# A change to a kernel

A Trainium2 kernel in raw Bass. Each change is traced through the code before it is run; then its result is given, and at the end why.

## The inputs

From the reference program:

~~~python
D_MODEL = 1024
BATCH = 1
SEQ = 256
DEPTH = 2
D_CONV = D_MODEL // 2
D_POOL = D_MODEL // 2
CONV_K = 31
POOL_WINDOWS = (2, 4, 8, 16)
N_POOL_GROUPS = len(POOL_WINDOWS)
POOL_GROUP = D_POOL // N_POOL_GROUPS
POOL_OUT_GROUP = D_MODEL // N_POOL_GROUPS
N_BRANCHES = 2
D_IN = 2 * D_CONV + D_POOL + N_BRANCHES * D_MODEL
N_EXPERT_GROUPS = 4
EXPERTS_PER_GROUP = 8
N_EXPERTS = N_EXPERT_GROUPS * EXPERTS_PER_GROUP
TOP_K = 2
D_EXPERT = D_MODEL // 4
N_MOD = 6
EPS = 1e-6
HEAD_DIM = 64
N_HEADS = D_MODEL // HEAD_DIM
SWA_Q_HEADS = N_HEADS // 2
SWA_KV_HEADS = max(1, SWA_Q_HEADS // 4)
MOBA_HEADS = N_HEADS - SWA_Q_HEADS
SWA_WIDTH = SWA_Q_HEADS * HEAD_DIM
SWA_KV_WIDTH = SWA_KV_HEADS * HEAD_DIM
MOBA_WIDTH = MOBA_HEADS * HEAD_DIM
MIX_WIDTH = SWA_WIDTH + MOBA_WIDTH
IN_COLS = SWA_WIDTH + 2 * SWA_KV_WIDTH + 3 * MOBA_WIDTH
SWA_WINDOW = 128
SWA_BLOCK = 128
MOBA_BLOCK = 256
MOBA_TOPK = 3
MOBA_Q_CHUNK = 128
T5_BUCKETS = 32
T5_MAX_DIST = 128
N_MOD_2 = 9
def setup_inputs(seed=0):
    out = dict(first_inputs(seed))
    for name, value in second_inputs(seed + 1).items():
        if name != "x":
            out[name + "_2"] = value
    return out
def setup_inputs(seed=0):
    import zlib
    import numpy as np
    out = dict(_drawn_inputs(seed))
    spreads = {}
    factors = {'conv_b': 4.547,
     'conv_ln_g': 3.743,
     'conv_ln_b': 7.085,
     'b_conv_out': 5.677,
     'b_router_group': 27.118,
     'b_router_expert': 6.597,
     'mix_b_in_2': 5.396,
     'attn_sinks_2': 4.4,
     'group_gain_2': 7.184,
     'ada_b_2': 2.836}
    for name, (base, spread) in spreads.items():
        noise = np.random.default_rng([zlib.crc32(name.encode()), seed]).standard_normal(out[name].shape)
        drawn = base * np.exp(spread * noise) if base else spread * noise
        out[name] = __import__('jax').numpy.asarray(drawn.astype(out[name].dtype))
    for name, factor in factors.items():
        out[name] = (out[name] * factor).astype(out[name].dtype)
    return out
~~~

## The kernel

This version passes the check below. Parts that the changes do not touch are left out, as marked.

~~~python
# ... lines 1 to 3 stand in the diff
import concourse.bass as bass
from concourse import mybir
F32 = mybir.dt.float32
F32R = mybir.dt.float32r
ALU = mybir.AluOpType
ACT = mybir.ActivationFunctionType
X = mybir.AxisListType.X
P = 128
T = 256
D = 1024
KD = D // P
# ... lines 15 to 20 stand in the diff
PAD = TAPS - 1
WINDOWS = (2, 4, 8, 16)
UPAD = 16
GRP = 4
EPG = 8
NE = GRP * EPG
NL = GRP + NE
HD = 64
NH = 16
# ... lines 30 to 34 left out
UNITS_FF = 2816 // 256
RING = 4
BUF = 3 * KD * 256
COLS = 768
AC = COLS // P
ARENA = 10560
WINDOWS_MAX = T // P
SLOTS = GRP * P
AHEAD = 3
# ... lines 44 to 51 left out
ADA_2 = [None] * AHEAD + [5 + 2 * i for i in range(9)]
# ... lines 53 to 60 left out
PIECES_FF = 6 * UNITS_FF
# ... lines 62 to 68 left out
ROWS_1 = dict(norm1=(0, 8), ada=(8, 48), conv_b=(56, 4), ln_g=(60, 4), ln_b=(64, 4), out_b=(68, 8),
# ... lines 70 to 73 left out
ROWS_3 = dict(q=(0, 4), k=(4, 1), qb=(5, 4), kb=(9, 4), gain=(13, 8))
NR_3 = 21
ROW_LOADS = 9
# ... lines 77 to 83 stand in the diff
def build(nc, a, out, scratch):
    with ExitStack() as ctx:
        def sb(name, shape):
            return ctx.enter_context(nc.sbuf_tensor(name, shape, F32))
# ... lines 88 to 95 left out
        tA = arena[:, ARENA + KD * T:].rearrange("p (k t) -> p k t", k=KD)
# ... lines 97 to 102 left out
        rstd = std
        ident = sb("ident", [P, P])
        ones = sb("ones", [P, P])
        eps = sb("eps", [P, 1])
# ... lines 107 to 109 left out
        mod = sb("mod", [P, 72])
        gs = sb("gs", [P, KD])
        cvec = sb("cvec", [P, 2 * KD])
        fvec = sb("fvec", [P, KD])
        wr = sb("wr", [P, KD, NL])
# ... lines 115 to 119 left out
        before = sb("before", [P, P])
        ahead = sb("ahead", [P, AHEAD * AC])
        cnext = sb("cnext", [P, KD])
# ... lines 123 to 128 stand in the diff
        hsp = nc.alloc_sbuf_tensor_at("hsp", [P, 2, KD, T], F32R, offset=at)
        at += 4 * 2 * KD * T
# ... lines 131 to 138 left out
        ga, at = carve(0, KD, T)
        gb, at = carve(at, KD, T)
        vpad, at = carve(at, KC, PAD + T)
        cv, at = carve(at, KC, T)
        sg, at = carve(at, KC, T)
        upad, at = carve(at, KC, UPAD + T)
        w1, at = carve(at, KC, UPAD + T)
        w2, at = carve(at, KC, UPAD + T)
        assert at <= ARENA
        hg, at = carve(0, WINDOWS_MAX, KD * SLOTS)
# ... lines 149 to 151 left out
        yg, at = carve(at, WINDOWS_MAX, D)
        gselT, at = carve(at, WINDOWS_MAX, GRP * T)
        gselT = gselT.rearrange("p w (g t) -> p w g t", g=GRP)
        actT, at = carve(at, 2, WINDOWS_MAX * 2 * P)
# ... lines 156 to 169 left out
        qa, at = carve(0, 4, T)
        ka, at = carve(at, 1, T)
        va, at = carve(at, TH, P)
        qb, at = carve(at, 4, T)
        kb, at = carve(at, 4, T)
        vb, at = carve(at, TH, 2 * T)
        yT, at = carve(at, KD, T)
        sc, at = carve(at, 4, 384)
        pr, at = carve(at, 4, 384)
        pt, at = carve(at, 2, 384)
# ... lines 180 to 188 left out
        S = Named(**{n: s for n, s in zip(NAMES, cleared)})
        act_own, dve_own, pool_own, pe_own = cleared[-4:]
        block = ctx.enter_context(nc.Block())
        class Own:
# ... lines 193 to 197 left out
            def wait(self):
                self.eng.wait_ge(self.s, self.n)
            def link(self, ins):
                self(ins)
                self.wait()
        def turn(blk, l, unit):
            return l * ((UNITS_1, UNITS_2)[blk] // RING) + (0, L * UNITS_1 // RING)[blk] + unit // RING
        def wait_landed(eng, blk, l, unit, extra=0, parts=(0, 1)):
            for part in parts:
                eng.wait_ge(landed[unit % RING][part], (turn(blk, l, unit) + extra + 1) * (32, 16)[part])
        def release(eng, unit, parts=(0, 1)):
            for part in parts:
                eng.sem_inc(free[unit % RING][part], 1)
        def units_in(u):
            return u - 1 if u >= AHEAD else 1
        def boundary(eng, own, n, clears=False):
            eng.drain().then_inc(arrived, 1)
            if clears:
                eng.wait_ge(arrived, (n + 1) * 4)
                eng.sem_inc(all_in, 1)
                first, last = cleared[0].num, cleared[-1].num
# ... lines 219 to 223 left out
        def w3(unit):
            return ring[:, unit % RING, :].rearrange("p (g k n) -> p g k n", g=3, k=KD)
# ... lines 226 to 252 left out
        def row(v, blk_rows, name, i=0, n=1):
            at = blk_rows[name][0] + i
            return v[:, at:at + n]
        vA, vB = vec[:, 0, :], vec[:, 1, :]
        @block.sync
        def _(sp):
# ... lines 259 to 269 left out
            def ada_unit(blk, l, w, u, extra=0, col=None):
                unit = (ADA_1, ADA_2)[blk][u]
                acquire(blk, l, unit, extra)
                ada_columns(unit, w, l, slice(u * COLS, (u + 1) * COLS) if col is None else bass.ds(col, COLS))
# ... lines 274 to 288 left out
            def group_unit(blk, l, unit, w, groups):
# ... lines 290 to 292 left out
                for g, col in enumerate(groups):
                    cols = slice(col * 256, (col + 1) * 256)
                    last = g == len(groups) - 1
                    parts = ((0, KD),) if not last or len(groups) == 3 else (
# ... lines 297 to 450 left out
        def _(pe):
            own = Own(pe, pe_own)
            mm = nc.tensor.matmul
            def project(dst, wk, rhs, n=KD):
                for k in range(n):
                    last = mm(dst, wk(k), rhs(k), start=(k == 0), stop=(k == n - 1))
# ... lines 457 to 469 stand in the diff
                for c in range(AC):
                    last = mm(ps[:, bank, col + c:col + c + 1], acc[:, slot, c * P:(c + 1) * P], ones[:, 0:1],
                              start=True, stop=True)
                last.then_inc(S.ada_sum, 1)
# ... lines 474 to 478 left out
            def thrice(dst, slot, n, w, v_hi, v_lo, start, stop):
                hi, lo = (w(split_part(slot, part, n)) for part in range(2))
# ... lines 481 to 483 left out
            def gate_up(at, count, ready=None):
                for q in range(4):
# ... lines 486 to 495 left out
                    last.then_inc(S.wused, 1)
            def down(at, count, slot, first, final):
                for c in range(2):
                    pe.wait_ge(S.wlo, count + c + 1)
                    for d in range(KD):
                        last = thrice(ps[:, 4 + d // 2, d % 2 * T:(d % 2 + 1) * T], (at + c) % SPLITS, 4 + c,
# ... lines 502 to 507 stand in the diff
                release(pe, unit)
            def experts(l, nw):
                def up(e, j0, j1):
                    unit = EXPERT_1[e]
                    if j0 == 0:
                        if nw == 2:
                            wait_landed(pe, 0, l, unit, parts=(0,))
# ... lines 515 to 518 left out
                    for j in range(j0, j1):
# ... lines 520 to 522 left out
                        for k in (2 * j, 2 * j + 1):
                            if nw == 1:
                                hi, lo = (hsg[:, part, k, g * P:(g + 1) * P] for part in range(2))
# ... lines 526 to 536 left out
                def turn_act(e):
# ... lines 538 to 542 left out
                    for w in range(nw):
                        src = act_1[:, e % 2, :] if nw == 1 else act[:, e % 2, w, :]
# ... lines 545 to 548 left out
                def down_slots(e):
# ... lines 550 to 555 left out
                    first, final = e % EPG == 0, e % EPG == EPG - 1
                    for c in range(2):
                        p = down_piece(e, c)
                        if nw == 1:
                            pe.wait_ge(S.wlo, p + 1)
                            hi, lo = (act_r[:, e % 2, part, c * P:(c + 1) * P] for part in range(2))
# ... lines 562 to 575 left out
                def scatter(g):
# ... lines 577 to 579 left out
                    for p in range(4):
                        if 4 * g + p >= 2:
                            pe.wait_ge(S.xs, 4 * g + p - 1)
                        bank = 6 + p % 2 if nw == 1 else 3 - p % 2
# ... lines 584 to 631 left out
            with pe.Fori(0, L) as l:
# ... lines 633 to 638 left out
                for i in range(14):
# ... lines 640 to 655 left out
                    for c in range(2):
# ... lines 657 to 660 left out
                        else:
                            last = project(ps[:, i % 4, c * T:(c + 1) * T],
                                           lambda k: w3(unit)[:, g, k, c * P:(c + 1) * P], hk)
                    last.then_inc(S.proj, 1)
# ... lines 665 to 676 stand in the diff
                        last.then_inc(S.ln2, 1)
# ... lines 678 to 712 left out
                        ada_later(5)
# ... lines 714 to 724 stand in the diff
                        at = hf * D + k * P
# ... lines 726 to 778 left out
            with pe.Fori(0, L) as l:
                sum_squares(0)
                pe.wait_ge(rows_in, (l + L + 1) * (16 * ROW_LOADS))
                vectors(NR_2, NR_3)
# ... lines 783 to 790 stand in the diff
                    if f:
                        pe.wait_ge(S.prod, base)
                    gate_up(0, pb, KD * f)
# ... lines 794 to 802 stand in the diff
                            gate_up(10 + 6 * j, i * 24 + pb + 10 + 6 * j)
                            dn(1 + j, 14 + 6 * j, i * 24 + pb + 14 + 6 * j, i * 4 + base + j + 2)
                            if f == 0:
                                pe.wait_ge(S.ada_mod, i * 4 + j + units_in(2))
# ... lines 807 to 824 stand in the diff
                        for c in range(2):
                            last = project(ps[:, bank, c * T:(c + 1) * T],
                                           lambda k: w3(unit)[:, g, k, c * P:(c + 1) * P], hk)
                        last.then_inc(S.mm, 1)
                    m0, m1, m2 = MIX_2
                    wait_landed(pe, 1, l, m0)
                    for b in range(2):
# ... lines 832 to 837 stand in the diff
                    project(ps[:, 2, 0:T], lambda k: w3(m0)[:, 2, k, 0:P], hk)
                    for hf in range(TH):
                        last = project(ps[:, 2, T + hf * P:T + (hf + 1) * P],
# ... lines 841 to 855 left out
                    for hf in range(TH):
                        evicted(S.qk, 4 + hf)
                        project(ps[:, 3 * (1 - hf), :], lambda k: h[:, k, hf * P:(hf + 1) * P],
# ... lines 859 to 864 stand in the diff
                            return qa[r:r + HD, i % 4, :], ka[r:r + HD, 0, :], lambda b: va[:, b, r:r + HD]
# ... lines 866 to 870 left out
                    for i in range(NH + 3):
                        if i < NH:
                            q, k, _ = head(i)
                            if i >= 2:
                                pe.wait_ge(S.sc, i - 1)
                            mm(ps[:, 4 + i % 2, 0:T], q[:, P:T], k, start=True, stop=True)
                            mm(ps[:, 4 + i % 2, T:384], q[:, 0:P], k[:, 0:P], start=True, stop=True).then_inc(S.S, 1)
# ... lines 878 to 883 stand in the diff
                                last = pe.transpose(ps[:, 6 + t % 2, n * P:(n + 1) * P], pr[:, t % 4, at:at + P],
# ... lines 885 to 887 left out
                        if t >= 0:
                            _, _, v = head(t)
                            pe.wait_ge(S.pt, t + 1)
# ... lines 891 to 893 left out
                            bank = t // 2 % 2
# ... lines 895 to 918 left out
        @block.scalar
# ... lines 920 to 937 stand in the diff
            def xk(k):
                return x[:, k, :]
            def high(at, count, l, unit, n, extra=0):
                if n in (0, 4):
                    wait_landed(eng, 1, l, unit, extra, (n // 4,))
                if not isinstance(count, int) or count >= SPLITS:
                    eng.wait_ge(S.wused, count - SPLITS + 1)
                act_(split_part(at % SPLITS, 0, n), piece(unit, n), ACT.Identity).then_inc(S.whi, 1)
            def gate_silu(slot, count):
                eng.wait_ge(S.wused, count)
                act_(silu[:, slot, :, :], ps[:, 0:2, 0:T], ACT.Silu).then_inc(S.sil, 1)
# ... lines 949 to 963 left out
            def experts(l, nw):
# ... lines 965 to 987 left out
                for e in range(NE):
# ... lines 989 to 995 left out
                    if nw == 1:
                        act_(act_r[:, e % 2, 0, :], ps[:, 2, 0:2 * P], ACT.Identity).then_inc(S.at, 1)
# ... lines 998 to 1003 left out
            act_(cvec[:], ps[:, 4, 0:16], ACT.Silu).then_inc(init_v, 1)
            eng.wait_ge(init_v, 1)
            act_(fvec[:], ps[:, 4, 16:24], ACT.Identity).then_inc(init_v, 1)
            eng.wait_ge(bias_w, 1)
# ... lines 1008 to 1017 stand in the diff
                         ACT.Sigmoid).then_inc(S.ev, 1)
# ... lines 1019 to 1023 left out
                for i in range(6, 14):
                    eng.wait_ge(S.proj, i + 1)
# ... lines 1026 to 1045 stand in the diff
                    act_(tA.rearrange("p k t -> p (k t)")[:, j * 512:(j + 1) * 512], ps[:, j, :], ACT.Identity
                         ).then_inc(S.ht, 1)
                eng.wait_ge(S.log, 1)
# ... lines 1049 to 1054 stand in the diff
                with eng.If(fullest > P):
                    gather(2)
                    experts(l, 2)
                after_moe, own.n = own.n, before_moe
                with eng.Else():
                    gather(1)
# ... lines 1061 to 1086 stand in the diff
                    gate_silu(base % 2, pb + 4)
                    hi(6, 1, 2)
# ... lines 1089 to 1109 left out
                    hi(63, 9, 5)
                    gate_silu((base + 10) % 2, pb + 62)
# ... lines 1112 to 1125 stand in the diff
                    for n, (dst, c0, bank, name) in enumerate(tiles):
                        eng.wait_ge(S.mm, n + 1)
                        cs = range(1 if name == "k" else 2)
# ... lines 1129 to 1131 left out
                        last.then_inc(S.qk, 1)
                    eng.wait_ge(small[1], (l + 1) * (16 * SMALL_2))
                    for i in range(NH + 3):
                        if i < NH:
                            st = stat[:, i % 4, :]
                            eng.wait_ge(S.nm, i + 1)
                            act_(pr[:, i % 4, 0:T], sc[:, i % 4, 0:T], ACT.Exp, bias=st[:, 2:3], accum_out=st[:, 4:5])
                            last = act_(pr[:, i % 4, T:384], sc[:, i % 4, T:384], ACT.Exp, bias=st[:, 3:4],
                                        accum_out=st[:, 5:6])
                            if i < SWA:
# ... lines 1142 to 1147 stand in the diff
                            if t >= 2:
                                eng.wait_ge(S.pv, t - 1)
                            act_(pt[:, t % 2, :], ps[:, 6 + t % 2, 0:384], ACT.Identity).then_inc(S.pt, 1)
                        t = i - 3
# ... lines 1152 to 1160 stand in the diff
                eng.wait_ge(out_s, j + 1)
                act_(tA.rearrange("p k t -> p (k t)")[:, j * 512:(j + 1) * 512], ps[:, j, :], ACT.Identity
                     ).then_inc(out_e, 1)
        @block.vector
        def _(eng):
            v_ = nc.vector
            own = Own(eng, dve_own)
            def ada_unit(blk, l, unit, n, slot, cond, extra=0, k0=0, k1=KD):
                w = wada(unit)
                if k0 == 0:
                    wait_landed(eng, blk, l, unit, extra)
                    if isinstance(n, int) and n >= 2:
                        eng.wait_ge(S.ada_sum, n - 1)
                for k in range(k0, k1):
                    if k == 0:
                        last = v_.tensor_scalar(acc[:, slot, :], w[:, 0, :], cond[:, 0:1], None, ALU.mult)
                    else:
                        eng.wait_ge(S.ada_part, n * (KD - 1) + k)
                        last = v_.scalar_tensor_tensor(acc[:, slot, :], w[:, k, :], cond[:, k:k + 1],
                                                       acc[:, slot, :], ALU.mult, ALU.add)
                    last.then_inc(S.ada_part if k < KD - 1 else S.ada_acc, 1)
                if k1 == KD:
                    eng.wait_ge(S.ada_acc, n + 1)
                    release(eng, unit)
            def ada_mod(u, bias_at, bank):
                eng.wait_ge(S.ada_sum, u - AHEAD + 1)
                v_.tensor_tensor(mod[:, bass.ds(u * AC, AC)], ps[:, bank, 0:AC], vA[:, bass.ds(u * AC + bias_at, AC)],
                                 ALU.add).then_inc(S.ada_mod, 1)
            def mod_ahead(bias_at):
                n = AHEAD * AC
                v_.tensor_tensor(mod[:, 0:n], ahead[:], vA[:, bias_at:bias_at + n], ALU.add).then_inc(S.ada_mod, 1)
            def keep_ahead(n, bank):
                eng.wait_ge(S.ada_sum, n)
                v_.tensor_copy(ahead[:], ps[:, bank, 0:AHEAD * AC]).then_inc(S.ada_mod, 1)
# ... lines 1195 to 1204 stand in the diff
                eng.wait_ge(S.whi, count + 1)
                v_.tensor_tensor(split_part(at % SPLITS, 1, n), piece(unit, n), split_part(at % SPLITS, 0, n, F32),
                                 ALU.subtract).then_inc(S.wlo, 1)
                if n in (3, 5):
                    eng.wait_ge(S.wlo, count + 1)
                    release(eng, unit, (n // 4,))
            def product(slot, count):
                eng.wait_ge(S.sil, count)
                v_.tensor_tensor(silu[:, slot, :, :], silu[:, slot, :, :], ps[:, 0:2, T:2 * T], ALU.mult
                                 ).then_inc(S.prod, 1)
            def low_act(slot, count):
# ... lines 1216 to 1223 stand in the diff
                                            ).then_inc(S.hl, 1)
            def copy_vectors(n_a, n_b):
# ... lines 1226 to 1228 left out
                own.wait()
            v_.memset(ones[:], 1.0).then_inc(consts, 1)
            v_.memset(eps[:], EPS).then_inc(consts, 1)
            eng.wait_ge(init_t, 2)
            v_.tensor_tensor(ga.rearrange("p k t -> p (k t)")[0:NH, 0:384], ps[0:NH, 5, 0:384],
                             gb.rearrange("p k t -> p (k t)")[0:NH, 0:384], ALU.add).then_inc(bias_w, 1)
# ... lines 1235 to 1251 left out
            with eng.Fori(0, L) as l:
# ... lines 1253 to 1258 left out
                    v_.tensor_copy(cnext[:], cvec[:, 0:KD])
                with eng.Else():
# ... lines 1261 to 1269 stand in the diff
                                     ps[:, 2 * pair, :].rearrange("p (c t) -> p c t", c=2), ALU.mult
                                     ).then_inc(S.v, 1)
                    eng.wait_ge(S.v, pair + 1)
                def conv(c):
                    own(v_.tensor_scalar(cv[:, c, :], vpad[:, c, 0:T], vB[:, c:c + 1],
                                         row(vA, ROWS_1, "conv_b", c), ALU.mult, ALU.add))
                    for j in range(1, TAPS):
                        own.wait()
# ... lines 1278 to 1311 left out
                eng.wait_ge(S.ada_mod, units_in(3))
                for j in range(KD):
                    eng.wait_ge(S.o_t, j // 2 + 1)
                    v_.scalar_tensor_tensor(x[:, j, :], ps[:, j // 2, j % 2 * T:j % 2 * T + T],
                                            mod[:, 16 + j:17 + j], x[:, j, :], ALU.mult, ALU.add
                                            ).then_inc(S.xm, 1)
                    if j == 3:
# ... lines 1319 to 1327 stand in the diff
                d2, e2 = rt[:, 88:90], rt[:, 90:92]
                gmax, gsum, gmin = rt[:, 92:94], rt[:, 94:96], rt[:, 96:98]
                m1, c1, m2, c2 = (rt[:, 98 + 2 * i:100 + 2 * i] for i in range(4))
# ... lines 1331 to 1402 left out
                def experts(nw):
# ... lines 1404 to 1435 left out
                    def add_group(g):
                        for p in range(4):
# ... lines 1438 to 1440 left out
                            bank = 6 + p % 2 if nw == 1 else 3 - p % 2
# ... lines 1442 to 1490 left out
            with eng.Fori(0, L) as l:
                def mod2(n):
                    ada_mod(n, 0, 3)
                def post(n, j, factor, gate_at, ready=None):
# ... lines 1495 to 1497 left out
                    eng.wait_ge(S.rstd, n + 1)
                    for k in range(KD):
# ... lines 1500 to 1505 stand in the diff
                for f in range(2):
                    base, pb, units = UNITS_FF * f, PIECES_FF * f, (FFN_2A, FFN_2B)[f]
                    def lo(at, e, n, i=None):
                        low(at, pb + at if i is None else i * 24 + pb + at, units[e], n)
                    def ada_now(k0, k1, j=0, i=None):
                        if f == 0:
                            n, extra = (j, 0) if i is None else (i * 4 + j, i * 2)
                            ada_unit(1, l, ADA_2[AHEAD + j], n, j % 2, c2, extra, k0, k1)
                    def ada_next(u, k0, k1):
# ... lines 1515 to 1552 stand in the diff
                            lo(13 + 6 * j, 2 + j, 3, i)
# ... lines 1554 to 1562 left out
                            if f == 0:
                                mod2(i * 4 + AHEAD + j)
# ... lines 1565 to 1583 stand in the diff
                        last = v_.tensor_tensor(va[:, hf, :], ps[:, 2, T + hf * P:T + (hf + 1) * P], vbias[:, 0:P],
                                                ALU.add)
                    last.then_inc(S.vv, 1)
                    for hf in range(TH):
# ... lines 1588 to 1593 stand in the diff
                            bank = ps[:, 4 + i % 2, :]
# ... lines 1595 to 1597 left out
                            v_.scalar_tensor_tensor(sc[:, i % 4, T:384], bank[:, T:384], HD ** -0.5,
                                                    bias[:, i, P:T], ALU.mult, ALU.add).then_inc(S.sc, 1)
                            eng.wait_ge(S.sc, i + 1)
# ... lines 1601 to 1621 left out
                        v_.scalar_tensor_tensor(yT[:, k, :], yT[:, k, :], row(vB, ROWS_3, "gain", k),
                                                rstd[:, k // 4 * T:k // 4 * T + T], ALU.mult, ALU.mult
                                                ).then_inc(S.yn, 1)
# ... lines 1625 to 1628 left out
        def _(eng):
# ... lines 1630 to 1648 left out
            with eng.Fori(0, L) as l:
# ... lines 1650 to 1654 left out
                src = upad
                for s in range(KC):
# ... lines 1657 to 1660 left out
                    src = dst
# ... lines 1662 to 1669 left out
                for j in range(4):
                    eng.wait_ge(S.ya, 2 * j + 2)
                    g_.tensor_tensor(ga[:, 2 * j:2 * j + 2, :], ga[:, 2 * j:2 * j + 2, :], gb[:, 2 * j:2 * j + 2, :],
                                     ALU.add).then_inc(S.mix, 1)
                for e in range(NE):
                    eng.wait_ge(S.wused, up_piece(e, 3) + 1)
                    release(eng, EXPERT_1[e], (0,))
                    if e:
                        eng.wait_ge(S.wused, down_piece(e - 1, 1) + 1)
                        release(eng, EXPERT_1[e - 1], (1,))
                eng.wait_ge(S.wused, down_piece(NE - 1, 1) + 1)
                release(eng, EXPERT_1[NE - 1], (1,))
                boundary(eng, own, l + 1)
# ... lines 1683 to 1689 stand in the diff
_INS = ["x", "c", "mixer_norm_g", "w_ada", "b_ada", "w_in", "conv_w", "conv_b", "conv_ln_g", "conv_ln_b",
# ... lines 1691 to 1721 left out
~~~

## The check

Each version is built for the chip and then run in the instruction-level simulator with its race detector on. The run must end, and the outputs must be finite and agree with the reference within bounds. A version can fail by a data race, a semaphore race, a deadlock, NaN or inf, wrong values, a read of memory that it has not written, or a refusal by the build. The simulator fills memory that was never written with NaN and refuses most reads of bytes that still belong to an earlier tile. The race detector takes semaphore waits and drains, with what follows from them, as order. Queue order serves between TensorE's matmuls and transposes, except in the row-tile case below; on another engine it does not order a compute instruction's write after an earlier compute instruction's read, whatever the distance. It also counts as data races, when nothing orders them, two engines on one PSUM bank and 32-partition quadrant, reads included; two matmuls from different row tiles of one tiling mode into one bank and quadrant; and two Pool instructions in which different Q7 cores both read or both write the same 16 partitions, the cores being counted from each operand's start partition. A wait on an engine's compute instruction covers its earlier compute instructions. Most reads of SBUF or PSUM bytes last written under another tensor's name are refused, padding included.

## Change 1, to the kernel above

~~~diff
--- before.py
+++ after.py
@@ -1,3 +1,4 @@
+import itertools
 import math
 from contextlib import ExitStack
 import numpy as np
@@ -15,6 +16,8 @@
 TH = T // P
 L = 2
 EPS = 1e-6
+POOL_ADDS = 5
+X_ORDER = [0, 1, 2, 5, 3, 6, 7, 4]
 DC = 512
 KC = DC // P
 TAPS = 31
@@ -77,7 +80,7 @@
 SMALL_1, SMALL_2 = 4, 5
 NAMES = ("vec_t vec ada_acc ada_sum ada_mod sq sum std rstd hn h proj ev v conv ln1 lnc lnq ln2 lnd lnr lnz lns "
          "upad pooled yb_t yb ya_t ya mix o_t xm log_t log ada_part lexp pad ht_t ht sel rank route gath_t gath "
-         "gt_t gt cs_t cs gathl whi wlo wused prod ph hl atl sil act at_t at yg sc_t xs xe mm qk vv S sc nm e p T pt pv y yn post xp end").split()
+         "gt_t gt cs_t cs gathl whi wlo wused prod ph hl atl sil act at_t at yg sc_t xs xe mm qk vv S sc nm e p T pt pv y yn post xp xd dn end").split()
 class Named(dict):
     def __getattr__(self, name):
         return self[name]
@@ -123,6 +126,7 @@
         most = ctx.enter_context(nc.sbuf_tensor("most", [1, 1], mybir.dt.int32))
         cslot = sb("cslot", [P, WINDOWS_MAX, NE])
         stat = sb("stat", [P, 4, 8])
+        none = sb("none", [P, 16])
         ps = ctx.enter_context(nc.psum_tensor("ps", [P, 8, 512], F32))
         wsp = nc.alloc_sbuf_tensor_at("wsp", [P, SPLITS, 2, PIECE], F32R, offset=arena_at)
         at = arena_at + 4 * SPLITS * 2 * PIECE
@@ -457,13 +461,13 @@
                 return last
             def hk(k):
                 return h[:, k, :]
-            def sum_squares(n, parts=1, bank=2):
-                for k in range(KD):
-                    pe.wait_ge(S.sq, 8 * n + k + 1)
+            def sum_squares(n, parts=1, bank=2, order=range(KD)):
+                for i, k in enumerate(order):
+                    pe.wait_ge(S.sq, 8 * n + i + 1)
                     half = k * parts // KD
                     per = KD // parts
                     last = mm(ps[:, bank, half * T:half * T + T], ones[:], tA[:, k, :],
-                              start=(k % per == 0), stop=(k % per == per - 1))
+                              start=(i % per == 0), stop=(i % per == per - 1))
                 last.then_inc(S.sum, 1)
             def ada_sum(n, slot, bank, col=0):
                 pe.wait_ge(S.ada_acc, n + 1)
@@ -502,6 +506,8 @@
                                       lambda w: w[:, d * P:(d + 1) * P],
                                       asp[:, slot, 0, c, :], asp[:, slot, 1, c, :],
                                       start=(first and c == 0 and d % 2 == 0), stop=(final and c == 1))
+                        if final and c == 1 and d in (1, 3, 5):
+                            last.then_inc(S.dn, 1)
                     last.then_inc(S.wused, 1)
             def free_after(s, count, unit):
                 pe.wait_ge(s, count)
@@ -665,12 +671,12 @@
                     if g == 2 or i == 13:
                         pe.wait_ge(S.proj, i + 1)
                         release(pe, unit)
-                    if i == 10:
+                    if i == 11:
                         for c in range(KC):
                             pe.wait_ge(S.conv, c + 1)
                             last = mm(ps[:, 6, 0:T], ones[:], cv[:, c, :], start=(c == 0), stop=(c == KC - 1))
                         last.then_inc(S.ln1, 1)
-                    elif i == 11:
+                    elif i == 12:
                         for c in range(KC):
                             pe.wait_ge(S.lnq, c + 1)
                             last = mm(ps[:, 7, 0:T], ones[:], sg[:, c, :], start=(c == 0), stop=(c == KC - 1))
@@ -714,11 +720,12 @@
                 ada_later(6)
                 sum_squares(1, bank=6)
                 pe.wait_ge(small[0], (l + 1) * (16 * SMALL_1))
-                for k in range(KD):
-                    pe.wait_ge(S.h, KD + k + 1)
                 for hf in range(TH):
-                    last = project(ps[:, 4, hf * NL:(hf + 1) * NL], lambda k: h[:, k, hf * P:(hf + 1) * P],
-                                   lambda k: wr[:, k, :])
+                    for k in range(KD):
+                        if hf == 0:
+                            pe.wait_ge(S.h, KD + k + 1)
+                        last = mm(ps[:, 4, hf * NL:(hf + 1) * NL], h[:, k, hf * P:(hf + 1) * P], wr[:, k, :],
+                                  start=(k == 0), stop=(k == KD - 1))
                 last.then_inc(S.log_t, 1)
                 for hf in range(TH):
                     for k in range(KD):
@@ -783,8 +790,8 @@
                 for f in range(2):
                     base, pb = UNITS_FF * f, PIECES_FF * f
                     if f:
-                        sum_squares(5)
                         ada_sum(9, 1, 3, 0)
+                        sum_squares(5, order=X_ORDER)
                     def dn(e, at, count, done, first=False, final=False):
                         pe.wait_ge(S.act, done)
                         down(at, count, (base + e) % 2, first, final)
@@ -794,9 +801,6 @@
                     pe.wait_ge(S.prod, base + 1)
                     gate_up(4, pb + 4)
                     dn(0, 8, pb + 8, base + 1, first=True)
-                    if f:
-                        ada_sum(10, 0, 3, AC)
-                        ada_sum(11, 1, 3, 2 * AC)
                     with pe.Fori(0, 2) as i:
                         for j in range(4):
                             pe.wait_ge(S.prod, i * 4 + base + j + 2)
@@ -807,18 +811,16 @@
                                 ada_sum(i * 4 + j, j % 2, 3)
                     pe.wait_ge(S.prod, base + 10)
                     gate_up(58, pb + 58)
+                    if f:
+                        ada_sum(10, 0, 3, AC)
+                        ada_sum(11, 1, 3, 2 * AC)
                     dn(9, 62, pb + 62, base + 10)
-                    if f == 0:
-                        pe.wait_ge(S.ada_mod, units_in(10))
-                        ada_sum(8, 0, 3)
                     dn(10, 64, pb + 64, base + 11, final=True)
                     sum_squares(1 if f == 0 else 6)
                     if f:
                         continue
-                    sum_squares(2)
-                    for k in range(KD):
-                        pe.wait_ge(S.h, KD + k + 1)
-                    pe.wait_ge(S.ada_mod, units_in(11))
+                    sum_squares(2, order=X_ORDER)
+                    pe.wait_ge(S.ada_mod, units_in(10))
                     def evicted(s, n):
                         pe.wait_ge(s, n)
                     def pair(bank, unit, g, c0):
@@ -832,6 +834,12 @@
                         for c in range(2):
                             at = (2 * b + c) * HD
                             for g in range(2):
+                                if b == 0 and c == 0 and g == 0:
+                                    for k in range(KD):
+                                        pe.wait_ge(S.h, KD + k + 1)
+                                        mm(ps[0:HD, 0, 0:T], w3(m0)[:, 0, k, 0:HD], hk(k),
+                                           start=(k == 0), stop=(k == KD - 1))
+                                    continue
                                 last = project(ps[g * HD:(g + 1) * HD, b, c * T:(c + 1) * T],
                                                lambda k: w3(m0)[:, g, k, at:at + HD], hk)
                         last.then_inc(S.mm, 1)
@@ -859,6 +867,7 @@
                                 lambda k: w3(m2)[:, 1:3, k, :]).then_inc(S.mm, 1)
                     pe.wait_ge(S.mm, 9)
                     release(pe, m2)
+                    ada_sum(8, 0, 7)
                     def head(i):
                         if i < SWA:
                             r = HD * (i // 4)
@@ -878,6 +887,8 @@
                         t = i - 2
                         if 0 <= t < NH:
                             pe.wait_ge(S.p, t + 1)
+                            if t == 1:
+                                pe.wait_ge(S.ada_mod, units_in(11))
                             if t >= 2:
                                 pe.wait_ge(S.pt, t - 1)
                             for n, at in enumerate((T, 0, P)):
@@ -920,18 +931,32 @@
         def _(eng):
             own = Own(eng, act_own)
             act_ = nc.scalar.activation
-            def squares(n, src, ready, first, each=1):
+            def square(k, src):
+                act_(tA[:, k, :], src, ACT.Square).then_inc(S.sq, 1)
+            def squares(src, ready=None, first=0):
                 for k in range(KD):
                     if ready is not None:
-                        eng.wait_ge(ready, first + k * each)
-                    act_(tA[:, k, :], src(k), ACT.Square).then_inc(S.sq, 1)
+                        eng.wait_ge(ready, first + k)
+                    square(k, src(k))
+            def squares_added(n):
+                for k in X_ORDER:
+                    if k < POOL_ADDS:
+                        eng.wait_ge(S.xp, POOL_ADDS * n + k + 1)
+                    else:
+                        eng.wait_ge(S.xd, (KD - POOL_ADDS) * (n - 1) + k + 1)
+                    square(k, x[:, k, :])
             def root(n, width=D, bank=2, cols=T):
                 eng.wait_ge(S.sum, n + 1)
                 act_(std[:, 0:cols], ps[:, bank, 0:cols], ACT.Sqrt, bias=eps[:, 0:1], scale=1.0 / width
                      ).then_inc(S.std, 1)
-            def shift(p, at, mods, split=False):
-                eng.wait_ge(S.ada_mod, units_in(mods - 1))
-                for k in range(KD):
+            tables = itertools.count()
+            def table(kind):
+                n = next(tables) % 16
+                act_(none[:, n:n + 1], eps[:], kind)
+            def shift(p, at, mods, split=False, k0=0, k1=KD):
+                if k0 == 0:
+                    eng.wait_ge(S.ada_mod, units_in(mods - 1))
+                for k in range(k0, k1):
                     eng.wait_ge(S.hn, KD * p + k + 1)
                     act_(hsp[:, 0, k, :] if split else h[:, k, :], h[:, k, :], ACT.Identity,
                          bias=mod[:, at + k:at + k + 1]).then_inc(S.h, 1)
@@ -1008,10 +1033,11 @@
             eng.dma_start(scratch, ga.rearrange("p k t -> p (k t)")[0:NH, 0:384]).then_inc(bias_r, 16)
             boundary(eng, own, 0)
             with eng.Fori(0, L) as l:
-                squares(0, xk, None, 0)
+                table(ACT.Sqrt)
+                squares(xk)
                 root(0, bank=6)
+                table(ACT.Sigmoid)
                 shift(0, 0, 3)
-                n = 0
                 for pair in range(2):
                     eng.wait_ge(S.proj, 2 + 2 * pair)
                     act_(sg[:, 2 * pair:2 * pair + 2, :], ps[:, 1 + 2 * pair, :].rearrange("p (c t) -> p c t", c=2),
@@ -1026,20 +1052,25 @@
                     gate, j = (ga, i - 6) if i < 10 else (gb, i - 10)
                     act_(gate[:, 2 * j:2 * j + 2, :], ps[:, i % 4, :].rearrange("p (c t) -> p c t", c=2),
                          ACT.Sigmoid).then_inc(S.ev, 1)
-                    if i == 10:
+                    if i == 11:
                         for c in range(KC):
                             eng.wait_ge(S.lnc, c + 1)
                             act_(sg[:, c, :], cv[:, c, :], ACT.Square).then_inc(S.lnq, 1)
-                    elif i == 11:
+                        table(ACT.Sqrt)
+                    elif i == 12:
                         eng.wait_ge(S.ln2, 1)
                         act_(std[:, 0:T], ps[:, 7, 0:T], ACT.Sqrt, bias=eps[:, 0:1], scale=1.0 / DC
                              ).then_inc(S.lnd, 1)
+                        table(ACT.Sigmoid)
+                table(ACT.Silu)
                 for c in range(KC):
                     eng.wait_ge(S.lnz, c + 1)
                     act_(cv[:, c, :], cv[:, c, :], ACT.Silu, bias=row(vA, ROWS_1, "ln_b", c),
                          scale=row(vA, ROWS_1, "ln_g", c)).then_inc(S.lns, 1)
-                squares(1, xk, S.xm, 1)
+                table(ACT.Sqrt)
+                squares(xk, S.xm, 1)
                 root(1, bank=6)
+                table(ACT.Exp)
                 shift(1, 24, 6)
                 for j in range(4):
                     eng.wait_ge(S.ht_t, j + 1)
@@ -1049,6 +1080,7 @@
                 act_(rt[:, 80:88], rt[:, 72:80], ACT.Exp).then_inc(S.lexp, 1)
                 eng.wait_ge(S.log, 2)
                 act_(rt[:, 90:92], rt[:, 88:90], ACT.Exp).then_inc(S.lexp, 1)
+                table(ACT.Silu)
                 eng.wait_ge(S.route, 1)
                 fullest = eng.value_load(most[0:1, 0:1], min_val=0, max_val=T)
                 before_moe = own.n
@@ -1061,26 +1093,30 @@
                     experts(l, 1)
                 assert own.n == after_moe
                 boundary(eng, own, l + 1)
-            squares(0, xk, None, 0)
+            table(ACT.Sqrt)
+            squares(xk)
             root(0)
             boundary(eng, own, L + 1)
             with eng.Fori(0, L) as l:
-                squares(0, xk, None, 0)
+                squares(xk)
                 root(0)
+                table(ACT.Silu)
                 for f in range(2):
                     base, pb, units = UNITS_FF * f, PIECES_FF * f, (FFN_2A, FFN_2B)[f]
                     step = 2 - f
                     def hi(at, e, n, i=None):
                         count, extra = (pb + at, 0) if i is None else (i * 24 + pb + at, i * step)
                         high(at, count, l, units[e], n, extra)
-                    for n in range(3):
-                        hi(n, 0, n)
+                    hi(0, 0, 0)
                     if f:
-                        squares(5, xk, S.xp, 9)
+                        squares_added(1)
                         root(5)
-                        shift(2, 48, 12, split=True)
-                    else:
-                        shift(0, 0, 3, split=True)
+                        table(ACT.Silu)
+                    p, at, mods = ((0, 0, 3), (2, 48, 12))[f]
+                    shift(p, at, mods, True, 0, 3)
+                    hi(1, 0, 1)
+                    shift(p, at, mods, True, 3, KD)
+                    hi(2, 0, 2)
                     hi(3, 0, 3)
                     hi(4, 1, 0)
                     hi(5, 1, 1)
@@ -1112,14 +1148,19 @@
                     hi(64, 10, 4)
                     high_act((base + 10) % 2, base + 11, pb + 58)
                     hi(65, 10, 5)
-                    eng.wait_ge(S.wused, pb + PIECES_FF)
-                    n = 6 * f + (1 - f)
-                    squares(n, lambda k: ps[:, 4 + k // 2, k % 2 * T:k % 2 * T + T], None, 0)
-                    root(n)
+                    table(ACT.Sqrt)
+                    for k in range(KD):
+                        if k % 2 == 0 and k < 6:
+                            eng.wait_ge(S.dn, 3 * f + k // 2 + 1)
+                        elif k == 6:
+                            eng.wait_ge(S.wused, pb + PIECES_FF)
+                        square(k, ps[:, 4 + k // 2, k % 2 * T:k % 2 * T + T])
+                    root(6 if f else 1)
                     if f:
                         continue
-                    squares(2, xk, S.xp, 1)
+                    squares_added(0)
                     root(2)
+                    table(ACT.Exp)
                     shift(1, 24, 7)
                     tiles = [(qa, 0, 0, "q"), (qa, 2, 1, "q"), (ka, 0, 2, "k"), (qb, 0, 3, "qb"), (qb, 2, 0, "qb"),
                              (kb, 0, 1, "kb"), (kb, 2, 2, "kb")]
@@ -1142,6 +1183,8 @@
                                 own(last)
                                 last = act_(st[:, 6:8], st[:, 2:4], ACT.Exp, bias=sinks[:, i:i + 1])
                             last.then_inc(S.e, 1)
+                        if i == NH:
+                            table(ACT.Sqrt)
                         t = i - 2
                         if 0 <= t < NH:
                             eng.wait_ge(S.T, t + 1)
@@ -1152,9 +1195,12 @@
                         if t >= 0 and t % 2:
                             eng.wait_ge(S.pv, t + 1)
                             act_(yT[:, t // 2, :], ps[:, t // 2 % 2, 0:T], ACT.Identity).then_inc(S.y, 1)
-                    squares(3, lambda k: yT[:, k, :], S.y, 1)
+                    squares(lambda k: yT[:, k, :], S.y, 1)
                     root(3, DC, 2, 2 * T)
-                    squares(4, lambda k: ps[:, 4 + k // 2, k % 2 * T:k % 2 * T + T], S.mm, 9 + 8, 0)
+                    for k in range(KD):
+                        if k % 2 == 0:
+                            eng.wait_ge(S.mm, 9 + k + 2)
+                        square(k, ps[:, 4 + k // 2, k % 2 * T:k % 2 * T + T])
                     root(4)
                 boundary(eng, own, l + L + 2)
             for j in range(4):
@@ -1195,10 +1241,13 @@
             def invert(n, cols=T):
                 eng.wait_ge(S.std, n + 1)
                 v_.reciprocal(rstd[:, 0:cols], std[:, 0:cols]).then_inc(S.rstd, 1)
-            def normalize(n, p, scale_at, gain):
-                own.link(v_.scalar_tensor_tensor(gs[:], mod[:, scale_at:scale_at + KD], 1.0, gain, ALU.add, ALU.mult))
-                eng.wait_ge(S.rstd, n + 1)
-                for k in range(KD):
+            def gains(scale_at, gain):
+                own(v_.scalar_tensor_tensor(gs[:], mod[:, scale_at:scale_at + KD], 1.0, gain, ALU.add, ALU.mult))
+            def normalize(n, k0=0, k1=KD):
+                if k0 == 0:
+                    own.wait()
+                    eng.wait_ge(S.rstd, n + 1)
+                for k in range(k0, k1):
                     v_.scalar_tensor_tensor(h[:, k, :], x[:, k, :], gs[:, k:k + 1], rstd[:, 0:T], ALU.mult, ALU.mult
                                             ).then_inc(S.hn, 1)
             def low(at, count, unit, n):
@@ -1216,8 +1265,8 @@
                 eng.wait_ge(S.ph, count)
                 v_.tensor_tensor(asp[:, slot, 1], silu[:, slot, :, :], asp[:, slot, 0].bitcast(F32), ALU.subtract
                                  ).then_inc(S.act, 1)
-            def low_tokens(p, at, n):
-                for k in range(KD):
+            def low_tokens(p, at, n, k0, k1):
+                for k in range(k0, k1):
                     eng.wait_ge(S.h, KD * n + k + 1)
                     v_.scalar_tensor_tensor(hsp[:, 1, k, :], h[:, k, :], mod[:, at + k:at + k + 1],
                                             hsp[:, 0, k, :].bitcast(F32), ALU.add, ALU.subtract
@@ -1261,9 +1310,10 @@
                     v_.tensor_copy(cnext[:], cvec[:, KD:2 * KD])
                 copy_vectors(NR_1, TAPS * KC)
                 mod_ahead(ROWS_1["ada"][0])
+                eng.wait_ge(S.ada_mod, units_in(2))
+                gains(8, row(vA, ROWS_1, "norm1", 0, KD))
                 invert(0)
-                eng.wait_ge(S.ada_mod, units_in(2))
-                normalize(0, 0, 8, row(vA, ROWS_1, "norm1", 0, KD))
+                normalize(0)
                 def glu(pair):
                     eng.wait_ge(S.ev, 1 + pair)
                     v_.tensor_tensor(vpad[:, 2 * pair:2 * pair + 2, PAD:], sg[:, 2 * pair:2 * pair + 2, :],
@@ -1319,9 +1369,10 @@
                         mod1(5)
                         ada1(6)
                 mod1(6)
+                eng.wait_ge(S.ada_mod, units_in(6))
+                gains(32, row(vA, ROWS_1, "norm2", 0, KD))
                 invert(1)
-                eng.wait_ge(S.ada_mod, units_in(6))
-                normalize(1, 1, 32, row(vA, ROWS_1, "norm2", 0, KD))
+                normalize(1)
                 eng.wait_ge(small[0], (l + 1) * (16 * SMALL_1))
                 lg = rt[:, 0:72].rearrange("p (h n) -> p h n", h=TH)
                 dg, eg = rt[:, 72:80], rt[:, 80:88]
@@ -1500,6 +1551,9 @@
                         v_.scalar_tensor_tensor(h[:, k, :], ps[:, 4 + k // 2, k % 2 * T:k % 2 * T + T],
                                                 gs[:, k:k + 1], rstd[:, 0:T], ALU.mult, ALU.mult
                                                 ).then_inc(S.post, 1)
+                    for k in range(POOL_ADDS, KD):
+                        eng.wait_ge(S.post, KD * j + k + 1)
+                        v_.tensor_tensor(x[:, k, :], x[:, k, :], h[:, k, :], ALU.add).then_inc(S.xd, 1)
                 c2 = cvec[:, KD:2 * KD]
                 copy_vectors(NR_2, NR_3)
                 mod_ahead(0)
@@ -1515,38 +1569,42 @@
                         if f:
                             ada_unit(1, l, AHEAD_2[u], 9 + u, (9 + u) % 2, cnext, 0, k0, k1)
                     if f:
+                        gains(56, vA[:, 88:96])
                         lo(0, 0, 0)
-                        lo(1, 0, 1)
                         invert(5)
-                        normalize(5, 2, 56, vA[:, 88:96])
                     else:
+                        eng.wait_ge(S.ada_mod, units_in(2))
+                        gains(8, vA[:, 72:80])
                         invert(0)
-                        eng.wait_ge(S.ada_mod, units_in(2))
-                        normalize(0, 0, 8, vA[:, 72:80])
+                    tokens = (2 * f, 48 * f, 2 * f)
+                    normalize(5 * f, 0, 2)
+                    if f == 0:
                         lo(0, 0, 0)
-                        lo(1, 0, 1)
-                    low_tokens(2 * f, 48 * f, 2 * f)
+                    for k in range(2, KD):
+                        low_tokens(*tokens, k - 2, k - 1)
+                        if k == 5:
+                            lo(1, 0, 1)
+                        normalize(5 * f, k, k + 1)
+                    low_tokens(*tokens, KD - 2, KD)
                     lo(2, 0, 2)
                     lo(3, 0, 3)
-                    ada_next(1, 0, 4)
                     lo(4, 1, 0)
-                    ada_next(1, 4, KD)
                     lo(5, 1, 1)
                     product(base % 2, base + 1)
                     lo(6, 1, 2)
                     low_act(base % 2, base + 1)
                     lo(7, 1, 3)
-                    ada_next(2, 0, 4)
+                    ada_next(1, 0, 4)
                     lo(8, 0, 4)
-                    ada_next(2, 4, KD)
+                    ada_next(1, 4, KD)
                     lo(9, 0, 5)
                     product((base + 1) % 2, base + 2)
                     lo(10, 2, 0)
                     low_act((base + 1) % 2, base + 2)
+                    ada_next(2, 0, 4)
                     lo(11, 2, 1)
+                    ada_next(2, 4, KD)
                     lo(12, 2, 2)
-                    if f:
-                        keep_ahead(12, 3)
                     with eng.Fori(0, 2) as i:
                         for j in range(4):
                             ada_now(0, 2, j, i)
@@ -1565,19 +1623,21 @@
                     lo(61, 10, 3)
                     lo(62, 9, 4)
                     lo(63, 9, 5)
-                    if f == 0:
-                        ada_unit(1, l, ADA_2[11], 8, 0, c2)
                     product((base + 10) % 2, base + 11)
                     lo(64, 10, 4)
                     low_act((base + 10) % 2, base + 11)
                     lo(65, 10, 5)
-                    if f == 0:
-                        mod2(11)
+                    if f:
+                        keep_ahead(12, 3)
+                    else:
+                        ada_unit(1, l, ADA_2[11], 8, 0, c2, 0, 0, 5)
                     post(1 if f == 0 else 6, 2 * f, 0.5, 16 + 48 * f)
                     if f:
                         continue
+                    gains(32, vA[:, 80:88])
                     invert(2)
-                    normalize(2, 1, 32, vA[:, 80:88])
+                    normalize(2)
+                    ada_unit(1, l, ADA_2[11], 8, 0, c2, 0, 5, KD)
                     eng.wait_ge(small[1], (l + 1) * (16 * SMALL_2))
                     eng.wait_ge(S.qk, 3)
                     for hf in range(TH):
@@ -1588,6 +1648,7 @@
                         eng.wait_ge(S.mm, 8 + hf)
                         v_.tensor_tensor(vb[:, hf, :], ps[:, 3 * (1 - hf), :], vbias[:, P:], ALU.add
                                          ).then_inc(S.vv, 1)
+                    ada_mod(11, 0, 7)
                     for i in range(NH + 1):
                         if i < NH:
                             st = stat[:, i % 4, :]
@@ -1683,7 +1744,7 @@
             boundary(eng, own, L + 1)
             with eng.Fori(0, L) as l:
                 for n in range(3):
-                    for k in range(KD):
+                    for k in range(POOL_ADDS):
                         eng.wait_ge(S.post, KD * n + k + 1)
                         g_.tensor_tensor(x[:, k, :], x[:, k, :], h[:, k, :], ALU.add).then_inc(S.xp, 1)
                 boundary(eng, own, l + L + 2)
~~~

### Trace

1. The hunks, in order.
- Constants: `itertools`, `POOL_ADDS = 5`, `X_ORDER`; semaphores `xd` and `dn`; SBUF tensor `none` [P, 16].
- PE: `sum_squares` takes an `order`; `down` increments `S.dn` at d = 1, 3, 5; the conv layer-norm sums move from i = 10, 11 to i = 11, 12; the router matmuls wait per k; in block 2, `ada_sum(9..11)` and `ada_sum(8)` move, the last to bank 7; the h waits move into the first matmul group.
- Scalar: `square`, `squares`, `squares_added`, `table`, partial `shift`; the post squares wait on `S.dn`, and those before `root(4)` wait on `S.mm` bank by bank.
- Vector: `gains` split from `normalize`; `low_tokens` takes a range; `post` adds x[5..7] and increments `S.xd`; ada work is moved.
- Pool: x adds only for k = 0..4.

2. `sum_squares` with `order=X_ORDER`. The wait is `S.sq >= 8*n+i+1`, with i the position. ACT squares in the same X_ORDER inside `squares_added`. i = 0 is k = 0 with start, i = 7 is k = 4 with stop. With parts = 1, `half = 0` and per = 8, so the whole group lands in columns 0:256. The call with parts = 2 keeps the default order, where i = k. X_ORDER [0,1,2,5,3,6,7,4] is a permutation of 0..7. Closed.

3. `S.dn`. `if final and c == 1 and d in (1, 3, 5)` gives three increments per f, since only `dn(10, ...)` has final=True. Bank 4 + d//2: d = 1 finishes bank 4, d = 3 bank 5, d = 5 bank 6. ACT waits 3f+1 before k = 0 and 1 (bank 4), 3f+2 before k = 2, 3f+3 before k = 4, and `S.wused` before k = 6 (bank 7). PE starts and completes matmuls in program order, as the Trainium skill's TensorE page states, so each increment covers its bank's earlier matmuls. No read meets a write in one bank. Closed.

4. `table`. Calls counted as built: loop 1 has Sqrt, Sigmoid, Sqrt, Sigmoid, Silu, Sqrt, Exp, Silu = 8; then one Sqrt; loop 2 has Silu, then f = 0: Sqrt, Exp, Sqrt, then f = 1: Silu, Sqrt = 6. The total is 15, below 16, so each instruction has its own column of `none`; a second trip lies past a `boundary` with a drain. `eps` is written under its own name by `v_.memset(eps[:], EPS)` ahead of boundary 0. `none` is 64 bytes per partition. Closed.

5. `gains` early, writing gs. Does `gains(32, ...)` overwrite gs while `post` still reads it? `post` now ends with `eng.wait_ge(S.post, KD * j + k + 1)` for k = 5..7, the last requiring 8(j+1), so every read of gs by this post is complete. Closed. `gains(56)` follows post j = 1 in the same way. `normalize` does `own.wait()` at k0 = 0, so the gs read-after-write is ordered.

6. The interleave at the head of f = 0. DVE: `normalize(0,0,2)` gives hn 2; `lo(0,0,0)` waits whi 1, and ACT issues `hi(0,0,0)` first. ACT `shift` k = 0..2 waits hn 1, 2, 3. DVE at k = 2: `low_tokens(0)` waits h 1, which needs only hn 1; then `normalize(2)` gives hn 3. At k = 5 `lo(1,0,1)` waits for whi 2: ACT needs hn 3, already given at k = 2. At k = 7 `low_tokens(5)` needs h 6, hence hn 6, given at k = 5. No cycle. Closed.

7. The x adds. Pool: `for k in range(POOL_ADDS)` gives 5 increments of `S.xp` per n, for n = 0, 1, 2. The ACT wait `POOL_ADDS * n + k + 1` asks for 1..5 at n = 0 and 6..10 at n = 1. That matches.
DVE: `for k in range(POOL_ADDS, KD)` gives three increments of `S.xd` per post: k = 5, 6, 7 become values 3j+1, 3j+2, 3j+3.
ACT: `eng.wait_ge(S.xd, (KD - POOL_ADDS) * (n - 1) + k + 1)`. With KD - POOL_ADDS = 3:
- n = 0, k = 5: 3·(−1) + 6 = 3, where the matching add gives 1.
- n = 0, k = 6: −3 + 7 = 4, where the matching add gives 2.
- n = 0, k = 7: −3 + 8 = 5, where the matching add gives 3.
The formula is right only for an even split, 4 and 4, where 4(n−1)+k+1 at k = 4 is 4n+1. With 5 and 3 it asks for two too many.

8. Can `S.xd` reach 4 while ACT waits there? ACT runs X_ORDER: k = 0, 1, 2 on xp 1, 2, 3; k = 5 on xd 3, met after the whole of post j = 0; k = 3 on xp 4; then k = 6 on xd 4. `S.xd` is a name new in this change and is incremented only in `post`. The first post is `post(1, 2*f, ...)` with f = 0, j = 0, leaving xd at 3. The next DVE steps are `gains(32, ...)`, then `invert(2)`, which waits `S.std >= 3`. That third increment is ACT's `root(2)`, behind `squares_added(0)`. So DVE cannot reach a second post.
PE: `sum_squares(2, order=X_ORDER)` takes positions 0..4 and stops at `S.sq >= 22` for position 5 (k = 6). Pool waits for `S.post >= 9`, from the second post. Sync increments no xd. All engines are held.

9. Could an older value of xd help? On the first trip of the second loop nothing has incremented it: the first loop contains no post. So the wait of 4 faces 3 on the first layer of block 2, on every schedule.

10. Remaining places, briefly. At f = 1 the n = 1 waits would be 6, 7, 8 against a count of 6 after two posts, the same fault, never reached. The moves to i = 11 and 12 in block 1 are consistent between PE (`S.ln1`, `S.ln2`) and ACT (`S.lnq`, `S.lnd`): ACT's i = 11 squares need lnc, from ln1 at PE's i = 11; the DVE side is left out. The router matmuls keep one start and one stop per hf, with every h wait taken during hf = 0. `ada_sum(8, 0, 7)` comes after the stall.

11. Does a race come first? Up to the stall, the new accesses are the tA writes (ordered after PE's sum 1 through std, rstd and post), the x[5..7] adds (after their `S.post` wait) and the early PSUM squares of step 3. Each has its wait. The certain fault is the threshold of step 7: ACT waits for xd 4 with only 3 available, and DVE, PE and Pool wait behind it. The forecast is a hang in the first trip of block 2.

Verdict before the run: it deadlocks (chance of passing: 2 in 100).

### Result

The version deadlocked.

~~~text
DeadlockException: Deadlock detected!
simulate(): machine quiescent with 34 timeline(s) still parked — deadlock:
  core 0 I-11815: parked on SemWait { wait: SyncWait { sync_type: semaphore, id: 140, ant_name: Some("std"), wait_mode: sem_ge_imm, wait_value: Some(3), wait_reg: None }, receive_overhead_ns: 7 }
  core 0 I-12687: parked on SemWait { wait: SyncWait { sync_type: semaphore, id: 210, ant_name: Some("post"), wait_mode: sem_ge_imm, wait_value: Some(9), wait_reg: None }, receive_overhead_ns: 35 }
[cut]
~~~

## Trying a fix

Steps 7 and 8 found it: `std` 3 is DVE in `invert(2)`, `post` 9 is Pool wanting the second post, both behind ACT's wait for `xd` 4 against 3. The message is cut before that wait. The threshold must be 3·n + k − 4.

~~~diff
--- before.py
+++ after.py
@@ -944,5 +944,5 @@
                         eng.wait_ge(S.xp, POOL_ADDS * n + k + 1)
                     else:
-                        eng.wait_ge(S.xd, (KD - POOL_ADDS) * (n - 1) + k + 1)
+                        eng.wait_ge(S.xd, (KD - POOL_ADDS) * n + k - POOL_ADDS + 1)
                     square(k, x[:, k, :])
             def root(n, width=D, bank=2, cols=T):
~~~

The waits become 1, 2, 3 for n = 0 and 4, 5, 6 for n = 1, each exactly its own add, so `root(2)` and `root(5)` can run. The lower thresholds still cover each x slice. New ground follows: `ada_sum(8, 0, 7)` needs `ada_acc` 9, supplied before the attention heads, and transpose t = 1 needs `ada_mod` 10, supplied by `ada_mod(11, 0, 7)`. Left-out lines there remain the risk. Chance of passing: 87 in 100.

The patched version passed the check.

The pass confirms the new threshold: each wait on `S.xd` now asks for the count that its own add gives, which cures the fault. No order is added beyond that and no overlap is given up; the split of five adds on Pool and three on Vector stays. The single `S.xd` wait stands in `squares_added`, so no other place needs mending. No run tested the other hunks alone, and the patched version was not run on a chip.

## Why change 1 failed

A wait for a count can end only if the increments that reach it do not themselves depend on that wait. Before the change Pool made all eight adds and counted them on one semaphore, `S.xp`, so the first index plus k was always the add's own position: 1 to 8 for `squares(2, xk, S.xp, 1)`, 9 to 16 for `squares(5, xk, S.xp, 9)`. The split gave Vector's share a count that starts again at 1. The code settles the chip: a count that nobody can supply leaves the engines waiting there too, and the Trainium skill's page on debugging hangs lists unsatisfiable semaphore waits as a cause.

The trace in hindsight. The forecast was right. Steps 7 and 8 decided it and hold: the first sets each wait against its add, and the second shows that no engine can bring the missing increment. The list of new accesses in step 11 is incomplete: it omits the writes to `none` and the earlier writes of `gs`, which steps 4 and 5 treat. The pass of the patched version, with only that line changed, shows that `S.dn`, `none`, the early `gains` and the interleave do not fail the check. Step 10 left the Vector side of the conv layer norm to left-out lines, and did not follow `ada_sum(8, 0, 7)`; the pass covers both.

To carry over. When work on a range is split between engines with a semaphore each, compute the wait value for the first and last index of each share and compare it with the increments that can be made without that wait ending; a formula that fits an even split can ask for increments that never come.
